# A change to a kernel

A Trainium2 kernel in Tile. Each change is traced through the code before it is run; then its result is given, and at the end why.

## The inputs

From the reference program:

~~~python
D_MODEL = 2048
BATCH = 1
SEQ = 512
DEPTH = 1
D_MIX = D_MODEL
CONV_CH = D_MIX // 2
HEAD_DIM = 64
N_Q_HEADS = (D_MIX - CONV_CH) // HEAD_DIM
N_KV_HEADS = 2
GQA_GROUP = N_Q_HEADS // N_KV_HEADS
ATTN_CH = N_Q_HEADS * HEAD_DIM
KV_CH = N_KV_HEADS * HEAD_DIM
IN_COLS = 2 * CONV_CH + ATTN_CH + 2 * KV_CH
CONV_K = 31
WINDOW = 128
BLOCK = 128
ROT_DIM = HEAD_DIM // 4
ROPE_THETA = 500000.0
EPS = 1e-6
N_KEYS = 128
N_EXPERTS = N_KEYS * N_KEYS
PEER_HEADS = 8
PEER_KEY_DIM = 256
PEER_HALF = PEER_KEY_DIM // 2
PEER_TOPK = 16
PEER_CHUNK = 128
kernel_name = "hymba_conv_swa_peer_layer"
_drawn_inputs = setup_inputs
def setup_inputs(seed: int = 0) -> dict:
    key = jax.random.key(seed)
    ks = jax.random.split(key, 20)
    f32 = jnp.float32
    nrm = lambda k, shape, s: jax.random.normal(k, shape, f32) * s
    positions = jnp.broadcast_to(jnp.arange(SEQ, dtype=jnp.int32)[None, :], (BATCH, SEQ))
    return {
        "x": nrm(ks[0], (BATCH, SEQ, D_MODEL), 1.0),
        "positions": positions,
        "norm1_g": 1.0 + nrm(ks[1], (D_MODEL,), 0.02),
        "w_in": nrm(ks[2], (D_MODEL, IN_COLS), D_MODEL ** -0.5),
        "b_in": nrm(ks[3], (IN_COLS,), 0.02),
        "conv_dw_w": nrm(ks[4], (CONV_K, CONV_CH), CONV_K ** -0.5),
        "conv_dw_b": nrm(ks[5], (CONV_CH,), 0.02),
        "conv_ln_g": 1.0 + nrm(ks[6], (CONV_CH,), 0.02),
        "conv_ln_b": nrm(ks[7], (CONV_CH,), 0.02),
        "q_norm_g": 1.0 + nrm(ks[8], (HEAD_DIM,), 0.02),
        "k_norm_g": 1.0 + nrm(ks[9], (HEAD_DIM,), 0.02),
        "attn_sinks": nrm(ks[10], (N_Q_HEADS,), 0.5),
        "w_out": nrm(ks[11], (D_MIX, D_MODEL), D_MIX ** -0.5),
        "norm2_g": 1.0 + nrm(ks[12], (D_MODEL,), 0.02),
        "peer_w_q": nrm(ks[13], (D_MODEL, PEER_HEADS * PEER_KEY_DIM), D_MODEL ** -0.5),
        "peer_sub_keys": nrm(ks[14], (PEER_HEADS, 2, N_KEYS, PEER_HALF), PEER_HALF ** -0.5),
        "peer_u": nrm(ks[15], (N_EXPERTS, D_MODEL), D_MODEL ** -0.5),
        "peer_v": nrm(ks[16], (N_EXPERTS, D_MODEL), PEER_HEADS ** -0.5),
    }
def setup_inputs(seed=0):
    import zlib
    import numpy as np
    out = dict(_drawn_inputs(seed))
    spreads = {}
    factors = {'norm1_g': 2.872,
     'conv_ln_g': 11.218,
     'conv_ln_b': 12.67,
     'q_norm_g': 6.997,
     'k_norm_g': 6.622,
     'attn_sinks': 119.524,
     'conv_dw_b': 6.376,
     'norm2_g': 5.5}
    for name, (base, spread) in spreads.items():
        noise = np.random.default_rng([zlib.crc32(name.encode()), seed]).standard_normal(out[name].shape)
        drawn = base * np.exp(spread * noise) if base else spread * noise
        out[name] = __import__('jax').numpy.asarray(drawn.astype(out[name].dtype))
    for name, factor in factors.items():
        out[name] = (out[name] * factor).astype(out[name].dtype)
    return out
~~~

## The kernel

This version passes the check below. Parts that the changes do not touch are left out, as marked.

~~~python
import math
from collections import deque
from contextlib import ExitStack
import concourse.bass as bass
import concourse.tile as tile
from concourse import mybir
from concourse._compat import with_exitstack
FT = mybir.dt.float32
FR = mybir.dt.float32r
I32 = mybir.dt.int32
U32 = mybir.dt.uint32
AF = mybir.ActivationFunctionType
OP = mybir.AluOpType
AX = mybir.AxisListType
T, D = 512, 2048
KC = D // 128
NT = T // 128
TD = 352
TA = T - 128
NB = TA - TD
LANES = 128 // NB
SB = 128 // LANES
GT = 16
AHEAD = 9
START = 10
END = 250.0
PUMP = 5.4
CONV_K = 31
HD, NQ = 64, 16
NK, PH, TOPK = 128, 8, 16
EPS = 1e-6
NEG = -1e30
C_N1, C_N2, C_CB, C_LG, C_LB, C_BA, C_BG, C_CW = 0, 16, 32, 40, 48, 56, 64, 72
N_PAR = C_CW + 8 * CONV_K
R_B, R_SK, R_QG, R_KG = 0, 1280, 1296, 1360
N_ROW = 1424
TWO_PI = 2.0 * math.pi
INV_FREQ = [500000.0 ** (-(2.0 * j) / 16.0) for j in range(8)]
def turn_parts():
    from fractions import Fraction
    pi = Fraction(314159265358979323846264338327950288419716939937510582097494459, 10 ** 62)
    left, parts = 1 / (2 * pi), []
    for _ in range(5):
        e = 0
# ... lines 45 to 47 left out
        part = Fraction(n) / Fraction(2) ** e
        parts.append(float(part))
        left -= part
    return parts
@with_exitstack
def hymba_layer(ctx: ExitStack, tc: tile.TileContext, xT, pos, par, row, wi, wo, wq, sk, ut, un, vt, vn,
                out_t, out_r, dbg=None):
    nc = tc.nc
    PS = bass.MemoryType.PSUM
    dbg = dbg or {}
    def dump(name, ap):
        if name in dbg:
            nc.sync.dma_start(dbg[name], ap)
    const = ctx.enter_context(tc.tile_pool(name="const", bufs=1))
    ring = ctx.enter_context(tc.tile_pool(name="ring", bufs=1))
    dram = ctx.enter_context(tc.tile_pool(name="dram", bufs=1, space=bass.MemoryType.DRAM))
    mm = ctx.enter_context(tc.tile_pool(name="mm", bufs=4, space=PS))
    aux = ctx.enter_context(tc.tile_pool(name="aux", bufs=4, space=PS))
    def aux_bank(shape, name):
        return aux.tile(shape, FT, name=name, tag="aux")
    queues = (deque(), deque())
    def later(cost, fn, *a, low=False):
        queues[low].append((cost, fn, a))
    credit = [0.0]
    def pump(us):
        credit[0] = min(credit[0] + us, us)
        for q in queues:
            while q and credit[0] > 0:
                cost, fn, a = q.popleft()
                fn(*a)
                credit[0] -= cost
    def drain(low=True):
        for q in queues[:1 + low]:
            while q:
                _, fn, a = q.popleft()
                fn(*a)
    specs = []
    order = [8, 9, 0, 10, 1, 11, 2, 12, 3, 4, 5, 6, 7]
    for g in order:
        specs += [wi[g, u] for u in range(4)]
    for h in (1, 0):
        for g in range(8):
            specs += [wo[g, 2 * h + u] for u in range(2)]
    for g in range(8):
        specs += [wq[g, u] for u in range(4)]
    def sweep(group):
        return [ut[e, u] for e in range(8 * group, 8 * group + 8) for u in range(2)]
    def fold(group):
        return [vt[group, s, u] for s in range(8) for u in range(2)]
    for g in range(AHEAD):
        specs += sweep(g)
    for g in range(AHEAD, 16):
        specs += sweep(g) + fold(g)
    for g in range(AHEAD):
        specs += fold(g)
    es_raw = ExitStack()
    raws = [(es_raw.enter_context(tc.tile_pool(name="raw0", bufs=1, side="right")), 2)]
    units, nxt = {}, [0, 0]
    def stream(upto):
        while nxt[0] < min(upto, len(specs)):
            i = nxt[0]
            nxt[0] += 1
            raw = raws[-1][0].tile([128, 1024], FT, name="w_raw", bufs=raws[-1][1])
            with tc.high_priority(offset=400 if i >= 4 else 0):
                nc.sync.dma_start(raw, specs[i])
            hi = ring.tile([128, 1024], FR, name="w_hi", bufs=3)
            lo = ring.tile([128, 1024], FR, name="w_lo", bufs=3)
            with tc.high_priority(offset=400):
                nc.scalar.activation(hi, raw, AF.Copy)
                nc.vector.tensor_tensor(lo, raw, hi.bitcast(FT), op=OP.subtract)
            units[i] = (hi, lo)
    def unit(ahead=1):
        i = nxt[1]
        nxt[1] += 1
        stream(i + 1 + ahead)
        return units.pop(i)
    P = const.tile([128, N_PAR], FT, name="par")
    nc.scalar.dma_start(P, par)
    posi = const.tile([128, NT], I32, name="posi")
    nc.scalar.dma_start(posi, pos)
    iof = const.tile([128, 128], FT, name="iof")
    nc.gpsimd.iota(iof, pattern=[[1, 128]], base=0, channel_multiplier=0, allow_small_or_imprecise_dtypes=True)
    dif = const.tile([128, 128], FT, name="dif")
    nc.gpsimd.iota(dif, pattern=[[1, 128]], base=0, channel_multiplier=-1, allow_small_or_imprecise_dtypes=True)
    ident = const.tile([128, 128], FT, name="ident")
    nc.vector.tensor_scalar(ident, dif, 0.0, None, op0=OP.is_equal)
    ones = const.tile([128, 128], FT, name="ones")
    nc.vector.memset(ones, 1.0)
    epsc = const.tile([128, 1], FT, name="epsc")
    nc.vector.memset(epsc, EPS)
    rstd = const.tile([128, T], FT, name="rstd")
    rrow = const.tile([128, NT], FT, name="rrow")
    def par_col(base, c):
        return P[:, base + c:base + c + 1]
    def inv_sqrt(dst, src, scale):
        nc.scalar.activation(dst, src, AF.Sqrt, bias=epsc, scale=scale)
        nc.vector.reciprocal(dst, dst)
    def split(hi, lo, src):
        nc.scalar.activation(hi, src, AF.Copy)
        nc.vector.tensor_tensor(lo, src, hi.bitcast(FT), op=OP.subtract)
    es_mix = ExitStack()
    mixpool = es_mix.enter_context(tc.tile_pool(name="mix", bufs=1, side="right"))
    mix_c = mixpool.tile([128, 8, T], FT, name="mix_c")
    es_a = ExitStack()
    pa_ = es_a.enter_context(tc.tile_pool(name="pa", bufs=1, side="right"))
    es_ma = ExitStack()
    mixpool = es_ma.enter_context(tc.tile_pool(name="mixa", bufs=1, side="right"))
    R = mixpool.tile([128, N_ROW], FT, name="rows")
    cosb = mixpool.tile([128, NT, 8], FT, name="cosb")
    sinb = mixpool.tile([128, NT, 8], FT, name="sinb")
    maskb = mixpool.tile([128, 256], FT, name="maskb")
    nc.vector.tensor_scalar(maskb[:, :128], dif, 0.0, NEG, op0=OP.is_le, op1=OP.mult)
    nc.vector.tensor_scalar(maskb[:, 128:], dif, 0.0, NEG, op0=OP.is_gt, op1=OP.mult)
    def rotary_table():
        MAGIC = 12582912.0
        with tc.tile_pool(name="rot", bufs=1) as rp:
            def t(name):
                return rp.tile([128, NT, 8], FT, name=name)
            posf = rp.tile([128, NT], FT, name="posf")
            nc.vector.tensor_copy(posf, posi)
            ang, a1, a2, p, q, f = (t("r" + str(i)) for i in range(6))
            for j in range(8):
# ... lines 170 to 174 left out
            def to_half(v, magic=MAGIC):
                nc.vector.tensor_scalar(q, v, magic, magic, op0=OP.add, op1=OP.subtract)
                nc.vector.tensor_tensor(v, v, q, op=OP.subtract)
            terms = []
            for i, c in enumerate(turn_parts()):
                terms.append((a1, c))
                if i < 4:
                    terms.append((a2, c))
            nc.vector.memset(f, 0.0)
            for a, c in reversed(terms):
# ... lines 185 to 189 left out
            LIM = 0.49999997
# ... lines 191 to 195 left out
    mix_a = mixpool.tile([128, 8, T], FT, name="mix_a")
    es_xg = ExitStack()
    xgp = es_xg.enter_context(tc.tile_pool(name="xg", bufs=1, side="right"))
    xh = xgp.tile([128, KC, T], FR, name="xh")
    xl = xgp.tile([128, KC, T], FR, name="xl")
    es_x = ExitStack()
    px = es_x.enter_context(tc.tile_pool(name="px", bufs=1, side="right"))
    ssq = px.tile([128, T], FT, name="ssq", bufs=1)
    for c in range(KC):
        if c % 4 == 0:
            stream(c // 4 + 1)
        xr = px.tile([128, T], FT, name="xr", bufs=4)
        nc.sync.dma_start(xr, xT[c])
        nc.scalar.activation(xh[:, c], xr, AF.Copy, scale=par_col(C_N1, c))
        nc.vector.scalar_tensor_tensor(xl[:, c], xr, par_col(C_N1, c), xh[:, c].bitcast(FT), op0=OP.mult,
                                       op1=OP.subtract)
        if c == 0:
            nc.scalar.activation(ssq, xr, AF.Square)
        else:
            sq = px.tile([128, T], FT, name="sq", bufs=2)
            nc.scalar.activation(sq, xr, AF.Square)
            nc.vector.tensor_tensor(ssq, ssq, sq, op=OP.add)
    warm_t = const.tile([128, 1], FT, name="warm")
    def warm(func, src):
        nc.scalar.activation(warm_t, src, func)
    def stat(dst, src, scale, rows, after=None):
        src = src if isinstance(src, (list, tuple)) else [src]
        ps = aux_bank([128, NT], "rowstat")
        for t in range(NT):
            for i, a in enumerate(src):
                nc.tensor.matmul(ps[:, t:t + 1], a[:, t * 128:(t + 1) * 128], ones[:a.shape[0], :1],
                                 start=i == 0, stop=i == len(src) - 1)
        inv_sqrt(rows, ps, scale)
        if after is not None:
            warm(after, rows[:, :1])
        pb = aux_bank([128, T], "stat")
        for t in range(NT):
            nc.tensor.matmul(pb[:, t * 128:(t + 1) * 128], rows[:, t:t + 1].to_broadcast([128, 128]), ident,
                             start=True, stop=True)
        if dst is not None:
            nc.scalar.activation(dst, pb, AF.Copy)
        return pb
    nc.sync.dma_start(R, row.to_broadcast([128, N_ROW]))
    nc.vector.tensor_scalar(R[:, R_QG:R_QG + HD], R[:, R_QG:R_QG + HD], 0.125, None, op0=OP.mult)
    rotary_table()
    stat(rstd, ssq, 1.0 / D, rrow)
    es_x.close()
    def conv_chunk(c, h):
        first = [True]
        def tap(k):
            w = par_col(C_CW, c * CONV_K + k)
            if k == 0:
                nc.vector.tensor_scalar(mix_c[:, c], h[:, :T], w, par_col(C_CB, c), op0=OP.mult, op1=OP.add)
            else:
                nc.vector.scalar_tensor_tensor(mix_c[:, c], h[:, k:k + T], w, mix_c[:, c], op0=OP.mult, op1=OP.add)
        for k in range(CONV_K):
            later(0.66, tap, k, low=True)
    at = ctx.enter_context(ExitStack())
    ap_ = at.enter_context(tc.tile_pool(name="at", bufs=1, side="right"))
    kT = ap_.tile([128, 2, 2, T], FR, name="kT")
    vh = ap_.tile([128, NT, 2, 128], FR, name="vh")
    vl = ap_.tile([128, NT, 2, 128], FR, name="vl")
    def row_group(nb):
        banks = [mm.tile([128, 2, 256], FT, name="mm") for _ in range(2)]
        for u in range(4):
            hi, lo = unit()
            for kc in range(4):
                k = 4 * u + kc
                s = slice(kc * 256, kc * 256 + 256)
                for t in range(NT):
                    o = banks[t // 2][:, t % 2]
                    ts = slice(t * 128, t * 128 + 128)
                    nc.tensor.matmul(o, xh[:, k, ts], hi[:, s], start=k == 0 and t % 2 == 0, stop=False,
                                     skip_group_check=True)
                    nc.tensor.matmul(o, xh[:, k, ts], lo[:, s], start=False, stop=False, skip_group_check=True)
# ... lines 271 to 273 left out
        qr = ap_.tile([128, NT, 4, HD], FT, name="qr", bufs=1)
        for t in range(NT):
            nc.vector.scalar_tensor_tensor(qr[:, t], banks[t // 2][:, t % 2].rearrange("p (h d) -> p h d", h=4),
                                           rrow[:, t:t + 1],
                                           R[:, R_B + nb * 256:R_B + nb * 256 + 256].rearrange("p (h d) -> p h d", h=4),
                                           op0=OP.mult, op1=OP.add)
        return qr
    def norm_rot(qr, nh, gcol):
        q = qr[:, :, :nh]
        n = NT * nh
        sq = ap_.tile([128, NT, 4, HD], FT, name="qsq", tag="sm", bufs=2)
        ss = ap_.tile([128, NT, 4], FT, name="qss", bufs=1)
        nc.scalar.activation(sq[:, :, :nh], q, AF.Square)
        nc.vector.tensor_reduce(ss[:, :, :nh], sq[:, :, :nh], axis=AX.X, op=OP.add)
        inv_sqrt(ss[:, :, :nh], ss[:, :, :nh], 1.0 / HD)
        nc.vector.tensor_tensor(q, q, ss[:, :, :nh, None].to_broadcast([128, NT, nh, HD]), op=OP.mult)
        gr = R[:, None, None, gcol:gcol + HD].to_broadcast([128, NT, nh, HD])
        nc.vector.tensor_tensor(q, q, gr, op=OP.mult)
# ... lines 292 to 294 left out
        tmp = ap_.tile([128, 4, NT, 4, 8], FT, name="rtmp", bufs=1)
        t0, t1, t2, t3 = (tmp[:, i, :, :nh] for i in range(4))
        nc.vector.tensor_tensor(t0, r1, cb, op=OP.mult)
        nc.vector.tensor_tensor(t1, r2, sb, op=OP.mult)
# ... lines 299 to 302 left out
    def do_kv(qr):
# ... lines 304 to 309 left out
        kd = ap_.tile([128, 2, NT, 2, 2, HD], FR, name="kd", tag="qd", bufs=1)
# ... lines 311 to 320 left out
    def do_q(g, qr):
        st = {}
        def prep():
            norm_rot(qr, 4, R_QG)
            qd = ap_.tile([128, NT, 4, 2, HD], FR, name="qd", tag="qd", bufs=1)
            nc.scalar.activation(qd[:, :, :, 0], qr, AF.Copy)
            nc.vector.tensor_tensor(qd[:, :, :, 1], qr, qd[:, :, :, 0].bitcast(FT), op=OP.subtract)
            st["qd"] = qd
            st["qT"] = ap_.tile([128, 4, T], FR, name="qT", bufs=1)
        def trans(h):
            ps = aux_bank([128, T], "qtr")
            for t in range(NT):
                nc.tensor.transpose(ps[:, t * 128:t * 128 + 128],
                                    st["qd"][:, t, h].rearrange("p a d -> p (a d)").bitcast(FT), ident)
            nc.scalar.activation(st["qT"][:, h], ps, AF.Copy)
        def scores(n):
            qT = st["qT"]
            lo = 128 if n == 0 else 0
            sm = ap_.tile([128, 4, 256], FT, name="sm", tag="sm", bufs=2)
            mx = ap_.tile([128, 6, 4], FT, name="mx", bufs=2)
# ... lines 341 to 365 left out
        def pv(n):
            sm, mx, lo = st.pop(n)
            parts = []
            for s in range(lo // 128, 2):
# ... lines 370 to 372 left out
                ph = ap_.tile([128, 4, 128], FR, name="ph", bufs=2)
                pl = ap_.tile([128, 4, 128], FR, name="pl", bufs=2)
                split(ph, pl, ps)
                parts.append((n - 1 + s, ph, pl))
            o = aux_bank([128, 2, 128], "pv")
            todo = []
# ... lines 379 to 382 left out
            for i, (a, b) in enumerate(todo):
                nc.tensor.matmul(o, a, b, start=i == 0, stop=i == len(todo) - 1)
            nc.scalar.activation(mix_a[:, 2 * g:2 * g + 2, n * 128:n * 128 + 128], o, AF.Copy)
        later(3.5, prep)
        for h in range(4):
            later(0.3, trans, h)
        later(1.6, scores, 0)
        for n in range(NT):
            later(0.8, soft, n)
            if n + 1 < NT:
                later(1.6, scores, n + 1)
            later(1.0, pv, n)
    def q_group(g):
        do_q(g, row_group(1 + g))
    lnp = {}
    def ln_add(c):
        if c == 1:
            lnp["s1"] = lnpool.tile([128, T], FT, name="s1")
            nc.vector.tensor_tensor(lnp["s1"], mix_c[:, 0], mix_c[:, 1], op=OP.add)
        elif c:
            nc.vector.tensor_tensor(lnp["s1"], lnp["s1"], mix_c[:, c], op=OP.add)
    def ln_mean():
        ps = aux_bank([128, T], "lnmu")
        nc.tensor.matmul(ps, ones, lnp["s1"], start=True, stop=True)
        lnp["mu"] = lnpool.tile([128, T], FT, name="mu")
        nc.scalar.activation(lnp["mu"], ps, AF.Copy, scale=1.0 / 1024.0)
    def ln_sub(c):
        nc.vector.tensor_tensor(mix_c[:, c], mix_c[:, c], lnp["mu"], op=OP.subtract)
        if c == 0:
            lnp["ss"] = lnpool.tile([128, T], FT, name="lnss")
            nc.scalar.activation(lnp["ss"], mix_c[:, c], AF.Square)
        else:
            sq = lnpool.tile([128, T], FT, name="lnsq", tag="sq2", bufs=2)
            nc.scalar.activation(sq, mix_c[:, c], AF.Square)
            nc.vector.tensor_tensor(lnp["ss"], lnp["ss"], sq, op=OP.add)
    def ln_stat():
        warm(AF.Sqrt, lnp["ss"][:, :1])
        lnp["r"] = stat(None, lnp["ss"], 1.0 / 1024.0, rrow, after=AF.Silu)
    def ln_out(c):
        nc.vector.tensor_tensor(mix_c[:, c], mix_c[:, c], lnp["r"], op=OP.mult)
        nc.scalar.activation(mix_c[:, c], mix_c[:, c], AF.Silu, scale=par_col(C_LG, c), bias=par_col(C_LB, c))
        split(mh[:, c], ml[:, c], mix_c[:, c])
    def glu_group(g):
        banks = [mm.tile([128, T], FT, name="mm") for _ in range(2)]
        for u in range(4):
            hi, lo = unit()
# ... lines 429 to 436 left out
        ta = pa_.tile([128, T], FT, name="ta", bufs=1)
        tg = pa_.tile([128, T], FT, name="tg", bufs=1)
        nc.vector.tensor_tensor(tg, banks[1], rstd, op=OP.mult)
        nc.vector.tensor_tensor(ta, banks[0], rstd, op=OP.mult)
        nc.scalar.activation(tg, tg, AF.Sigmoid, bias=par_col(C_BG, g))
        h = pa_.tile([128, CONV_K - 1 + T], FT, name="h", bufs=2)
        nc.gpsimd.memset(h[:, :CONV_K - 1], 0.0)
        nc.vector.scalar_tensor_tensor(h[:, CONV_K - 1:], ta, par_col(C_BA, g), tg, op0=OP.add, op1=OP.mult)
        conv_chunk(g, h)
    qr = row_group(0)
    later(9.0, do_kv, qr)
    for n in order[1:]:
        if n > 8:
            q_group(n - 9)
        else:
            glu_group(n)
    drain(low=False)
    at.close()
    dump("mix_a", mix_a)
    es_xg.close()
    gat = ctx.enter_context(tc.tile_pool(name="gat", bufs=1))
    rawp = ctx.enter_context(tc.tile_pool(name="rawp", bufs=1))
    es_x1 = ExitStack()
    x1p = es_x1.enter_context(tc.tile_pool(name="x1p", bufs=1))
    x1 = x1p.tile([128, KC, T], FT, name="x1")
    es_lm = ExitStack()
    lm = es_lm.enter_context(tc.tile_pool(name="lm", bufs=1))
    mah = lm.tile([128, 8, T], FR, name="mah")
    mal = lm.tile([128, 8, T], FR, name="mal")
    for c in range(8):
        split(mah[:, c], mal[:, c], mix_a[:, c])
    es_ma.close()
    es_m = ExitStack()
    mp = es_m.enter_context(tc.tile_pool(name="mp", bufs=1, side="right"))
    mh = mp.tile([128, 8, T], FR, name="mh")
    ml = mp.tile([128, 8, T], FR, name="ml")
    lnpool = mp
    def urgent(fn, *a):
        with tc.high_priority(offset=200):
            fn(*a)
    for c in range(8):
        later(0.6, ln_add, c, low=True)
# ... lines 479 to 482 left out
    ssq2 = mp.tile([128, T], FT, name="ssq2")
    def attn_half(c, bank):
        nc.scalar.activation(x1[:, c], bank, AF.Copy)
    def conv_half(c, bank):
        xr = mp.tile([128, T], FT, name="xr2", bufs=2)
        nc.sync.dma_start(xr, xT[c])
        if c < KC - 2:
            nc.vector.tensor_tensor(xr, bank, xr, op=OP.add)
            nc.vector.tensor_tensor(x1[:, c], x1[:, c], xr, op=OP.add)
        else:
            nc.vector.tensor_tensor(x1[:, c], x1[:, c], xr, op=OP.add)
            nc.vector.tensor_tensor(x1[:, c], bank, x1[:, c], op=OP.add)
        if c == 0:
            nc.scalar.activation(ssq2, x1[:, c], AF.Square)
        elif c == KC - 1:
            warm(AF.Sqrt, ssq2[:, :1])
            lnp["sq"] = mp.tile([128, T], FT, name="sq2", tag="sq2", bufs=2)
            nc.scalar.activation(lnp["sq"], x1[:, c], AF.Square)
        else:
            sq = mp.tile([128, T], FT, name="sq2", tag="sq2", bufs=2)
            nc.scalar.activation(sq, x1[:, c], AF.Square)
            nc.vector.tensor_tensor(ssq2, ssq2, sq, op=OP.add)
    def half_product(ah, al, evac, us):
        for g in range(8):
            banks = [mm.tile([128, T], FT, name="mm") for _ in range(2)]
            for u in range(2):
                hi, lo = unit()
                for kc in range(4):
                    k = 4 * u + kc
                    for j in range(2):
                        s = slice(kc * 256 + j * 128, kc * 256 + j * 128 + 128)
                        nc.tensor.matmul(banks[j], hi[:, s], ah[:, k], start=k == 0, stop=False)
                        nc.tensor.matmul(banks[j], hi[:, s], al[:, k], start=False, stop=False)
                        nc.tensor.matmul(banks[j], lo[:, s], ah[:, k], start=False, stop=k == 7)
                pump(us)
            for j in range(2):
                evac(2 * g + j, banks[j])
    half_product(mah, mal, attn_half, 3.3)
    es_lm.close()
    drain()
    for c in range(8):
        ln_out(c)
    dump("mix_c", mix_c)
    raws.append((rawp, 4))
    half_product(mh, ml, conv_half, 0.0)
    dump("x1", x1)
    yrow = gat.tile([128, D], FT, name="yrow", bufs=1)
    YB = dram.tile([NB, D], FT, name="YB")
    XB = dram.tile([NB, D], FT, name="XB")
    YA = dram.tile([128, D], FT, name="YA")
    def y_init(c4):
        ps = aux_bank([128, 512], "yrow")
        for c in range(4):
            nc.tensor.transpose(ps[:, c * 128:c * 128 + 128], x1[:, 4 * c4 + c, TA:], ident)
        nc.scalar.activation(yrow[:, c4 * 512:c4 * 512 + 512], ps, AF.Copy)
    for c4 in range(3):
        y_init(c4)
    stat(rstd, [ssq2, lnp["sq"]], 1.0 / D, rrow)
    y_init(3)
    nc.scalar.dma_start(YA, yrow)
    es_m.close()
    es_a.close()
    es_mix.close()
    es_raw.close()
    xnp = ctx.enter_context(ExitStack())
    np_ = xnp.enter_context(tc.tile_pool(name="xn", bufs=1, side="right"))
    nh = np_.tile([128, KC, T], FR, name="nh")
    nl = np_.tile([128, KC, T], FR, name="nl")
    es_e = ExitStack()
    eg = es_e.enter_context(tc.tile_pool(name="eg", bufs=1, side="right"))
    E1 = eg.tile([128, NT, PH, TOPK], FT, name="E1")
    E2 = eg.tile([128, NT, PH, TOPK], FT, name="E2")
    GA = eg.tile([128, NT, PH, TOPK], FT, name="GA")
    GA3 = gat.tile([128, 128], FT, name="GA3")
    idx = gat.tile([128, 128], I32, name="idx")
    xrow = gat.tile([128, D], FT, name="xrow", bufs=1)
    GB3 = gat.tile([128, SB], FT, name="GB3")
    idxb = gat.tile([128, SB], I32, name="idxb")
    tkp = ctx.enter_context(ExitStack())
    kp = tkp.enter_context(tc.tile_pool(name="tk", bufs=1, side="right"))
    es_t = ExitStack()
    xtp = es_t.enter_context(tc.tile_pool(name="xtp", bufs=1, side="right"))
    for c4 in range(4):
        ps = aux_bank([128, 512], "xrow")
        pb = aux_bank([128, 512], "xrowb")
        py = aux_bank([128, 512], "yrowb")
        for c in range(4 * c4, 4 * c4 + 4):
            tmp = xtp.tile([128, T], FT, name="xn", bufs=2)
            nc.vector.scalar_tensor_tensor(tmp, x1[:, c], par_col(C_N2, c), rstd, op0=OP.mult, op1=OP.mult)
            split(nh[:, c], nl[:, c], tmp)
            nc.tensor.transpose(ps[:, (c % 4) * 128:(c % 4) * 128 + 128], tmp[:, TA:], ident)
            nc.tensor.transpose(pb[:, (c % 4) * 128:(c % 4) * 128 + 128], tmp[:, TA - 128:TA], ident)
            nc.tensor.transpose(py[:, (c % 4) * 128:(c % 4) * 128 + 128], x1[:, c, TA - 128:TA], ident)
        nc.scalar.activation(xrow[:, c4 * 512:c4 * 512 + 512], ps, AF.Copy)
        for src, to in ((pb, XB), (py, YB)):
            xb = xtp.tile([128, 512], FT, name="xb", bufs=1)
            nc.scalar.activation(xb[128 - NB:], src[128 - NB:], AF.Copy)
            nc.scalar.dma_start(to[:, c4 * 512:c4 * 512 + 512], xb[128 - NB:])
    X1 = [dram.tile([128, TD], FT, name=f"X{c}") for c in range(KC)]
    for c in range(KC):
        nc.scalar.dma_start(X1[c], x1[:, c, :TD])
    es_x1.close()
    es_t.close()
    es_q = ExitStack()
    wqp = es_q.enter_context(tc.tile_pool(name="wqp", bufs=1, side="right"))
    hs = {}
    def top16(vals, inds, src, work):
        nc.vector.max(vals[:, 0:8], src)
        nc.vector.max_index(inds[:, 0:8], vals[:, 0:8], src)
        nc.vector.match_replace(work, vals[:, 0:8], src, -3.0e38)
        nc.vector.max(vals[:, 8:16], work)
        nc.vector.max_index(inds[:, 8:16], vals[:, 8:16], work)
    def head_sub(h, qh, ql, kh, kl):
        vv = kp.tile([128, NT, 2, 16], FT, name="vv", bufs=8)
        ii = kp.tile([128, NT, 2, 16], U32, name="ii", bufs=8)
        hs[h] = {"vv": vv, "ii": ii}
        hs[h]["sub"] = []
        st = kp.tile([128, 2, T], FT, name="subT", bufs=1)
        for p in range(2):
            ps = aux_bank([128, T], "subT")
# ... lines 603 to 606 left out
        for tp in range(2):
# ... lines 608 to 612 left out
            sub = kp.tile([128, 2, 2, 128], FT, name="sub", bufs=4)
            nc.scalar.activation(sub, ps, AF.Copy)
            hs[h]["sub"].append(sub)
    def first16(h, t):
        d = hs[h]
        for p in range(2):
            w = kp.tile([128, 128], FT, name="tkw", bufs=2)
            top16(d["vv"][:, t, p], d["ii"][:, t, p], d["sub"][t // 2][:, t % 2, p], w)
    def cands(h):
        d = hs[h]
        vv, ii = d["vv"], d["ii"]
        cand = kp.tile([128, NT, 112], FT, name="cand", bufs=2)
# ... lines 625 to 631 left out
        d["val"] = kp.tile([128, NT, 16], FT, name="val", bufs=2)
        d["ci"] = kp.tile([128, NT, 16], U32, name="ci", bufs=2)
        d["if"] = kp.tile([128, NT, 2, 16], FT, name="iif", bufs=2)
        nc.vector.tensor_copy(d["if"], ii)
    def second16(h, t):
        d = hs[h]
        w = kp.tile([128, 112], FT, name="tkw2", bufs=2)
        top16(d["val"][:, t], d["ci"][:, t], d["cand"][:, t], w)
    def gates(h):
        d = hs[h]
        val = d["val"]
        sm = kp.tile([128, NT], FT, name="gsum", bufs=2)
        e = kp.tile([128, NT, 16], FT, name="gexp", bufs=2)
# ... lines 645 to 650 left out
        it = kp.tile([128, 4, NT, 16], U32, name="dec_i", bufs=1)
        ft = kp.tile([128, 5, NT, 16], FT, name="dec_f", bufs=1)
# ... lines 653 to 666 left out
    def decode(h, half):
        d = hs[h]
        src = d["rc"][:, 2 * half]
        oh = kp.tile([128, NT, 16, 16], FT, name="dec_oh", bufs=1)
        nc.vector.tensor_tensor(oh, iof[:, None, None, 0:16].to_broadcast([128, NT, 16, 16]),
                                src[:, :, :, None].to_broadcast([128, NT, 16, 16]), op=OP.is_equal)
        nc.vector.tensor_tensor(oh, oh, d["if"][:, :, half, None, :].to_broadcast([128, NT, 16, 16]), op=OP.mult)
        dst = (E1, E2)[half]
        nc.vector.tensor_reduce(dst[:, :, h], oh, axis=AX.X, op=OP.add)
    def head_idx(h):
        s = slice(h * 16, h * 16 + 16)
        nc.vector.scalar_tensor_tensor(idx[:, s], E1[:, 3, h], 128.0, E2[:, 3, h], op0=OP.mult, op1=OP.add)
        nc.vector.tensor_copy(GA3[:, s], GA[:, 3, h])
    def head_topk(h):
        for t in range(NT):
            later(2.1, first16, h, t)
        later(0.8, cands, h, low=True)
        for t in range(NT):
            later(1.0, second16, h, t, low=True)
        later(2.5, gates, h, low=True)
        later(3.3, decode, h, 0, low=True)
        later(3.3, decode, h, 1, low=True)
        later(0.2, head_idx, h, low=True)
    def lane_lists():
        ps_ = slice(128 - NB, 128)
        ib = kp.tile([128, 128], I32, name="ib")
        e1 = E1[ps_, 2].rearrange("p h k -> p (h k)")
        e2 = E2[ps_, 2].rearrange("p h k -> p (h k)")
        ga = GA[ps_, 2].rearrange("p h k -> p (h k)")
        nc.vector.scalar_tensor_tensor(ib[ps_], e1, 128.0, e2, op0=OP.mult, op1=OP.add)
        for l in range(LANES):
            nc.scalar.dma_start(idxb[l * NB:l * NB + NB], ib[ps_, l * SB:l * SB + SB])
            nc.scalar.dma_start(GB3[l * NB:l * NB + NB], ga[:, l * SB:l * SB + SB])
    for h in range(PH):
        kr = wqp.tile([128, 2, 128], FT, name="kr", bufs=2)
        nc.sync.dma_start(kr, sk[h])
        kh = wqp.tile([128, 2, 128], FR, name="kh", bufs=2)
        kl = wqp.tile([128, 2, 128], FR, name="kl", bufs=2)
        split(kh, kl, kr)
        banks = [mm.tile([128, T], FT, name="mm") for _ in range(2)]
# ... lines 707 to 716 left out
        qh = wqp.tile([128, 2, T], FR, name="qhh", bufs=1)
        ql = wqp.tile([128, 2, T], FR, name="qhl", bufs=1)
# ... lines 719 to 725 left out
    H = [dram.tile([128, 4, TD], FT, name=f"H{i}") for i in range(32)]
    NCH = TD // GT
    G = dram.tile([16, 128, NCH, 8, GT], FT, name="G")
    pu = ctx.enter_context(tc.tile_pool(name="pu", bufs=1))
    h3 = gat.tile([128, 128 + SB], FT, name="h3")
    rows = {"x": xrow, "y": None}
    STEPS = 2 * (128 + SB)
    def gather(src, k, after):
        if done[0] % 3 < 2:
            g = pu.tile([128, D], FT, name="grow", bufs=2)
        else:
            g = gat.tile([128, D], FT, name="yrow" if src is un else "xrow", bufs=1)
        at = idx[:, k:k + 1] if k < 128 else idxb[:, k - 128:k - 127]
        i = nc.gpsimd.indirect_dma_start(out=g, out_offset=None, in_=src,
                                         in_offset=bass.IndirectOffsetOnAxis(ap=at, axis=0))
        if after is not None:
            tc.add_manual_dep(i.ins, after.ins.name,
                              mybir.DependencyInfo(mybir.DependencyClass.NoSync, mybir.DependencyReason.DATA),
                              reason="spreads the gathers over the dense sweep")
        return g
    def gather_step(n, after):
        k = n % (128 + SB)
        if n < 128 + SB:
            if k == 128:
                rows["x"] = gat.tile([128, D], FT, name="xrow", bufs=1)
# ... lines 751 to 754 left out
            if k % 16 == 15:
                s = slice(k - 15, k + 1)
                w = GA3[:, s] if k < 128 else GB3[:, k - 143:k - 127]
                nc.scalar.activation(h3[:, s], h3[:, s], AF.Gelu)
                nc.vector.tensor_tensor(h3[:, s], h3[:, s], w, op=OP.mult)
        else:
            if k == 0:
                rows["y"] = gat.tile([128, D], FT, name="yrow", bufs=1)
                nc.scalar.dma_start(rows["y"], YA)
            if k == 128:
                nc.scalar.dma_start(out_r[NB:], rows["y"])
                rows["y"] = gat.tile([128, D], FT, name="yrow", bufs=1)
# ... lines 767 to 772 left out
    def gather_until(n, after):
        while done[0] < min(n, STEPS):
            gather_step(done[0], after)
            done[0] += 1
    es_g = ExitStack()
    gpl = []
    def open_gates():
        tkp.close()
        pg = es_g.enter_context(tc.tile_pool(name="pg", bufs=1, side="right"))
        gpl.append(pg)
        gpl.append(pg.tile([128, 3, TD], FT, name="kt"))
    def transposes(t):
        pg, kt = gpl
        n = min(128, TD - t * 128)
        for i, src in enumerate((E1, E2, GA)):
            ps = aux_bank([128, 128], "ktr")
            nc.tensor.transpose(ps, src[:, t].rearrange("p h k -> p (h k)"), ident)
            nc.scalar.activation(kt[:, i, t * 128:t * 128 + n], ps[:, :n], AF.Copy)
    gt = {}
    def dense_gates(q):
        pg, kt = gpl
        c, part = divmod(q, GT // 4)
        if part == 0:
            gt[c] = pg.tile([128, 128, GT], FT, name="gt", bufs=2)
        oh = pg.tile([128, 2, 4, 128], FT, name="oh", bufs=2)
        og = pg.tile([128, 4, 128], FT, name="og", bufs=2)
# ... lines 799 to 801 left out
        for i in range(4):
            nc.scalar.activation(og[:, i], oh[:, 0, i], AF.Copy, scale=kt[:, 2, 4 * q + i:4 * q + i + 1])
        with tc.high_priority(offset=150):
            ps = aux_bank([128, 4, 128], "gps")
            for i in range(4):
# ... lines 807 to 817 left out
    def step(first, us):
        tick[0] += 1
        if tick[0] > START:
            gather_until(int((tick[0] - START) * STEPS / (END - START)) + 1, first)
        pump(us)
    def expert_tile(e, out):
        bank = mm.tile([128, TD], FT, name="mm")
        first = None
        for u in range(2):
            hi, lo = unit()
            for kc in range(8):
                k = 8 * u + kc
                s = slice(kc * 128, kc * 128 + 128)
                m = nc.tensor.matmul(bank, hi[:, s], nh[:, k, :TD], start=k == 0, stop=False)
                first = first or m
                nc.tensor.matmul(bank, hi[:, s], nl[:, k, :TD], start=False, stop=False)
                nc.tensor.matmul(bank, lo[:, s], nh[:, k, :TD], start=False, stop=k == KC - 1)
        nc.scalar.activation(out, bank, AF.Gelu)
        return first
    es_gl = ExitStack()
    glp = es_gl.enter_context(tc.tile_pool(name="glp", bufs=1))
    for e in range(8 * AHEAD):
        if e % 4 == 0:
            gl = glp.tile([128, 4, TD], FT, name="gl", bufs=2)
# ... lines 842 to 849 left out
    mg = ctx.enter_context(tc.tile_pool(name="mg", bufs=1))
    acc = mg.tile([128, KC, TD], FT, name="acc")
    fresh = [True]
    def load_gates(g):
        Gb = mg.tile([128, NCH, 8, GT], FT, name="Gb", bufs=1)
        nc.sync.dma_start(Gb, G[g])
        return Gb
    def new_a(pool):
        return tuple(pool.tile([128, 8, TD], FR, name=n, bufs=1) for n in ("ah", "al"))
    def gated(h, Gb, a, e):
        v = h.rearrange("p (c t) -> p c t", t=GT)
        nc.vector.tensor_tensor(v, v, Gb[:, :, e, :], op=OP.mult)
        split(a[0][:, e], a[1][:, e], h)
    def fold_group(a, us, last=False):
        ah, al = a
        for s in range(8):
            first = None
            banks = [mm.tile([128, TD], FT, name="mm") for _ in range(2)]
            for u in range(2):
                hi, lo = unit()
                for e in range(4):
                    ee = 4 * u + e
                    for j in range(2):
                        ws = slice(e * 256 + j * 128, e * 256 + j * 128 + 128)
                        m = nc.tensor.matmul(banks[j], hi[:, ws], ah[:, ee], start=ee == 0, stop=False)
                        first = first or m
                        nc.tensor.matmul(banks[j], hi[:, ws], al[:, ee], start=False, stop=False)
                        nc.tensor.matmul(banks[j], lo[:, ws], ah[:, ee], start=False, stop=ee == 7)
            for j in range(2):
                c = 2 * s + j
                old = acc[:, c]
                if fresh[0]:
                    old = mg.tile([128, TD], FT, name="hv", bufs=2)
                    nc.sync.dma_start(old, X1[c])
                nc.vector.tensor_tensor(acc[:, c], old, banks[j], op=OP.add)
                if last:
# ... lines 886 to 888 left out
    for g in range(AHEAD, 16):
        Gb = load_gates(g)
        a = new_a(mg)
        for e in range(8):
            h = mg.tile([128, TD], FT, name="hv", bufs=2)
# ... lines 894 to 896 left out
        if g == 15:
            xnp.close()
            pv_ = ctx.enter_context(tc.tile_pool(name="pv", bufs=1, side="right"))
            As = {}
            def prepare(n):
                Gb = load_gates(n)
                As[n] = new_a((pv_, mg)[n % 2])
                for i in range(2):
                    Hb = pv_.tile([128, 4, TD], FT, name="Hb", bufs=2)
                    nc.sync.dma_start(Hb, H[2 * n + i])
                    for e in range(4):
                        later(1.0, gated, Hb[:, e], Gb, As[n], 4 * i + e)
            prepare(0)
            fold_group(a, 1.2)
        else:
            fold_group(a, 0.0)
    for g in range(AHEAD):
# ... lines 914 to 918 left out
    fold_s = mg.tile([128, LANES, NB], FT, name="fold_s")
# ... lines 920 to 924 left out
    yo = pu.tile([128, D], FT, name="grow", bufs=2)
    for c4 in range(4):
# ... lines 927 to 929 left out
        nc.scalar.activation(yo[:NB, cs], ps[:NB], AF.Copy)
    nc.sync.dma_start(out_r[:NB], yo[:NB])
def layout(i):
    import numpy as np
    f = lambda a: np.ascontiguousarray(a)
    x = np.asarray(i["x"])[0]
    d = {}
    d["xT"] = f(x.T.reshape(KC, 128, T))
    d["pos"] = f(np.asarray(i["positions"]).reshape(NT, 128).T)
    w_in, b_in = np.asarray(i["w_in"]), np.asarray(i["b_in"])
    cols = lambda v, n: np.asarray(v).reshape(n, 128).T
    d["par"] = f(np.concatenate([
        cols(i["norm1_g"], 16), cols(i["norm2_g"], 16), cols(i["conv_dw_b"], 8), cols(i["conv_ln_g"], 8),
        cols(i["conv_ln_b"], 8), cols(b_in[:1024], 8), cols(b_in[1024:2048], 8),
        np.asarray(i["conv_dw_w"]).reshape(CONV_K, 8, 128).transpose(2, 1, 0).reshape(128, 8 * CONV_K)], axis=1))
    heads = [h for g in range(4) for h in (2 * g, 2 * g + 1, 8 + 2 * g, 9 + 2 * g)]
    qcols = [c for h in heads for c in range(2048 + 64 * h, 2048 + 64 * h + 64)]
    order = [c for k in range(8) for b in (0, 1024) for c in range(b + 128 * k, b + 128 * k + 128)]
    order += list(range(3072, 3328)) + qcols
    d["row"] = f(np.concatenate([b_in[3072:3328], b_in[qcols], np.asarray(i["attn_sinks"])[heads],
                                 np.asarray(i["q_norm_g"]), np.asarray(i["k_norm_g"])])[None, :])
    def tiles(w, n):
        return f(w.reshape(4, 4, 128, n, 256).transpose(3, 0, 2, 1, 4).reshape(n, 4, 128, 1024))
    d["wi"] = tiles(w_in[:, order], 13)
    w_out = np.asarray(i["w_out"])
    rows = list(range(1024)) + [1024 + 64 * h + j for c in range(8) for h in (c, 8 + c) for j in range(64)]
    d["wo"] = tiles(w_out[rows], 8)
    d["wq"] = tiles(np.asarray(i["peer_w_q"]), 8)
    d["sk"] = f(np.asarray(i["peer_sub_keys"]).transpose(0, 3, 1, 2))
    u, v = np.asarray(i["peer_u"]), np.asarray(i["peer_v"])
    d["ut"] = f(u.reshape(128, 128, 2, 8, 128).transpose(0, 2, 4, 3, 1).reshape(128, 2, 128, 1024))
    d["un"] = f(u)
    d["vt"] = f(v.reshape(16, 2, 4, 128, 8, 256).transpose(0, 4, 1, 3, 2, 5).reshape(16, 8, 2, 128, 1024))
    d["vn"] = f(v)
    return d
def kernel(**inputs):
    import numpy as np
    import concourse.bacc as bacc
    from concourse.bass_utils import run_bass_kernel_spmd
    nc = bacc.Bacc("TRN2", target_bir_lowering=False, num_devices=1)
    arrays = layout(inputs)
    args = [nc.dram_tensor(n, a.shape, mybir.dt.from_np(a.dtype), kind="ExternalInput").ap()
            for n, a in arrays.items()]
    out_t = nc.dram_tensor("out_t", (KC, 128, TD), FT, kind="ExternalOutput").ap()
    out_r = nc.dram_tensor("out_r", (T - TD, D), FT, kind="ExternalOutput").ap()
    with tile.TileContext(nc, schedule_with_timeline_sim=True) as tc:
        hymba_layer(tc, *args, out_t, out_r)
    r = run_bass_kernel_spmd(nc, [arrays], core_ids=[0]).results[0]
    y = np.concatenate([np.asarray(r["out_t"]).reshape(D, TD).T, np.asarray(r["out_r"])], axis=0)
    return np.ascontiguousarray(y)[None]
~~~

## The check

Each version is built for the chip and then run in the instruction-level simulator with its race detector on. The run must end, and the outputs must be finite and agree with the reference within bounds. A version can fail by a data race, a semaphore race, a deadlock, NaN or inf, wrong values, a read of memory that it has not written, or a refusal by the build. The simulator fills memory that was never written with NaN and refuses most reads of bytes that still belong to an earlier tile. Tile gives a tile its slot at its first write; tiles of one tag take their slots in the order in which the code first writes them, while other ready work may be reordered; a deadlock over slots is found when the kernel is built.

## Change 1, to the kernel above

~~~diff
--- before.py
+++ after.py
@@ -25,6 +25,7 @@
 START = 10
 END = 250.0
 PUMP = 5.4
+N_SMALL = 116
 CONV_K = 31
 HD, NQ = 64, 16
 NK, PH, TOPK = 128, 8, 16
@@ -91,9 +92,9 @@
     for g in range(8):
         specs += [wq[g, u] for u in range(4)]
     def sweep(group):
-        return [ut[e, u] for e in range(8 * group, 8 * group + 8) for u in range(2)]
+        return [ut[e] for e in range(8 * group, 8 * group + 8) for _ in range(2)]
     def fold(group):
-        return [vt[group, s, u] for s in range(8) for u in range(2)]
+        return [vt[group, s] for s in range(8) for _ in range(2)]
     for g in range(AHEAD):
         specs += sweep(g)
     for g in range(AHEAD, 16):
@@ -103,13 +104,28 @@
     es_raw = ExitStack()
     raws = [(es_raw.enter_context(tc.tile_pool(name="raw0", bufs=1, side="right")), 2)]
     units, nxt = {}, [0, 0]
+    pair = [None]
     def stream(upto):
         while nxt[0] < min(upto, len(specs)):
             i = nxt[0]
             nxt[0] += 1
-            raw = raws[-1][0].tile([128, 1024], FT, name="w_raw", bufs=raws[-1][1])
-            with tc.high_priority(offset=400 if i >= 4 else 0):
-                nc.sync.dma_start(raw, specs[i])
+            if len(raws) == 1 or (pair[0] is None and i % 2):
+                raw = raws[0][0].tile([128, 1024], FT, name="w_raw", bufs=raws[0][1])
+                with tc.high_priority(offset=400 if i >= 4 else 0):
+                    nc.sync.dma_start(raw, specs[i])
+            else:
+                if i % 2 == 0:
+                    if i >= N_SMALL and i // 2 % 3 == 2:
+                        pair[0] = raws[2].tile([128, 2, 1024], FT, name="w_raw", bufs=1)
+                    else:
+                        pair[0] = raws[1][0].tile([128, 2, 1024], FT, name="w_raw", bufs=raws[1][1])
+                    with tc.high_priority(offset=400):
+                        if i < N_SMALL:
+                            for u in range(2):
+                                nc.sync.dma_start(pair[0][:, u], specs[i + u])
+                        else:
+                            nc.sync.dma_start(pair[0].rearrange("p u c -> p (u c)"), specs[i])
+                raw = pair[0][:, i % 2]
             hi = ring.tile([128, 1024], FR, name="w_hi", bufs=3)
             lo = ring.tile([128, 1024], FR, name="w_lo", bufs=3)
             with tc.high_priority(offset=400):
@@ -523,7 +539,7 @@
     for c in range(8):
         ln_out(c)
     dump("mix_c", mix_c)
-    raws.append((rawp, 4))
+    raws.append((rawp, 2))
     half_product(mh, ml, conv_half, 0.0)
     dump("x1", x1)
     yrow = gat.tile([128, D], FT, name="yrow", bufs=1)
@@ -583,6 +599,7 @@
         nc.scalar.dma_start(X1[c], x1[:, c, :TD])
     es_x1.close()
     es_t.close()
+    raws.append(ctx.enter_context(tc.tile_pool(name="rawq", bufs=1)))
     es_q = ExitStack()
     wqp = es_q.enter_context(tc.tile_pool(name="wqp", bufs=1, side="right"))
     hs = {}
@@ -957,9 +974,9 @@
     d["wq"] = tiles(np.asarray(i["peer_w_q"]), 8)
     d["sk"] = f(np.asarray(i["peer_sub_keys"]).transpose(0, 3, 1, 2))
     u, v = np.asarray(i["peer_u"]), np.asarray(i["peer_v"])
-    d["ut"] = f(u.reshape(128, 128, 2, 8, 128).transpose(0, 2, 4, 3, 1).reshape(128, 2, 128, 1024))
+    d["ut"] = f(u.reshape(128, 128, 2, 8, 128).transpose(0, 4, 2, 3, 1).reshape(128, 128, 2048))
     d["un"] = f(u)
-    d["vt"] = f(v.reshape(16, 2, 4, 128, 8, 256).transpose(0, 4, 1, 3, 2, 5).reshape(16, 8, 2, 128, 1024))
+    d["vt"] = f(v.reshape(16, 2, 4, 128, 8, 256).transpose(0, 4, 3, 1, 2, 5).reshape(16, 8, 128, 2048))
     d["vn"] = f(v)
     return d
 def kernel(**inputs):
~~~

### Trace

**Step 1, the hunks.**
1. `N_SMALL = 116`: a new constant, an index into `specs`.
2. `sweep` and `fold` list `ut[e]` and `vt[group, s]` twice each instead of once per `u`.
3. `stream`: raw tiles become pairs `[128, 2, 1024]` from `raws[1]` (2 slots) or `raws[2]` (1 slot); `pair` carries the tile between two trips; the single form stays on `raws[0]`.
4. `raws.append((rawp, 2))`, formerly 4.
5. A new pool `rawq`, bufs=1, opened after `es_t.close()` and held by `ctx`.
6. `layout`: `ut` becomes [128, 128, 2048], `vt` [16, 8, 128, 2048].
No semaphore and no PSUM tile is touched.

**Step 2, does 116 match the list?** `wi` gives 13·4 = 52, `wo` 2·8·2 = 32 (84), `wq` 8·4 = 32 (116). Index 116 is thus the first `sweep` entry. Every `sweep` or `fold` adds 16, so an even `i` always opens a doubled entry. The constant agrees.

**Step 3, the switch between forms.** The first `half_product` takes units 52 to 67. Unit 67 calls `stream(69)`, so index 68 goes through `raws[0]` while `len(raws) == 1`. After the append, the first `unit()` is 68, with `stream(70)`: i = 69 is odd and `pair[0] is None`, so it takes `raws[0][0]`. That pool closes at `es_raw.close()`, after the second product. i = 70 is even: a pair from `raws[1][0]`, with `specs[70]` and `specs[71]` written to `[:, 0]` and `[:, 1]`. i = 71 reads `pair[0][:, 1]`. Both halves are written before their reads are traced. Nothing is stale here.

**Step 4, the end of the small range.** i = 114 loads `specs[114]` and `specs[115]`, both `wq`. i = 115 uses the second half. i = 116 has 58 % 3 = 1, so `raws[1][0]`, one DMA of `ut[0]`, [128, 2048], into `p (u c)`, also 2048 wide. i = 118 has 59 % 3 = 2, so `raws[2].tile`; `raws[2]` is a bare pool and is used bare. Is it present by then? The `wq` units run after the append of `rawq`, and unit 115 only reaches `stream(117)`. It is present.

**Step 5, the layouts.** For `ut` the reshape axes are (e, m, u, kc, p), and the transpose (0, 4, 2, 3, 1) gives (e, p, u, kc, m). Half u of a partition row is 8·128 columns, equal to the old `ut[e, u]`. For `vt` the axes are (g, u, e, p, s, c), and (0, 4, 3, 1, 2, 5) gives (g, s, p, u, e, c), with half u equal to the old `vt[g, s, u]`. Values agree with the `hi[:, s]` and `hi[:, ws]` slices.

**Step 6, slots of the raw pairs.** Could the one slot in `rawq` block? Pairs go in the order rawp, rawq, rawp, rawp, rawq and so on. Each pair is released when its two `split`-like reads (ACT into `hi`, DVE into `lo`) are done. Those need `w_hi`/`w_lo` slots, three of each, freed by matmuls of earlier units. `unit` asks for one ahead, so at most two are wanted at once. No later pair is needed to free an earlier one. This closes by the order in which `units.pop(i)` consumes them.

**Step 7, operand legality.** `raw = pair[0][:, i % 2]` is a [128, 1024] unit-step SBUF view. ACT Copy and DVE subtract take it, and `raw` and `hi` both start at partition 0. The DMA moves whole rows on 128 partitions. All legal.

**Step 8, does the extra pool fit?** `rawp` stays at 2·8192 = 16384 bytes, as 4·4096 was. `rawq` adds 8192 bytes for the rest of the kernel. The tightest printed place seems to be the loop `for g in range(AHEAD, 16)` before g = 15, where `mg` is open and `xn` is still needed by `expert_tile` (`nh[:, k, :TD]`); `xnp.close()` comes only at `g == 15`.

Bytes per partition, with NB = 32, LANES = 4, SB = 32, NCH = 22:
- `const`: par 320·4 = 1280; iof, dif, ident, ones 2048; rstd 2048; posi, epsc, rrow, warm 40 raw, or 128 when each is rounded to 32. 5416 to 5504.
- `ring`: 6·4096 = 24576.
- `gat`: yrow 8192, xrow 8192, GA3 512, idx 512, GB3 128, idxb 128, h3 160·4 = 640. 18304.
- `rawp`: 16384.
- `rawq`: 8192.
- `pu`: grow 2·8192 = 16384.
- `mg`: acc 16·352·4 = 22528; Gb 22·8·16·4 = 11264; ah and al 2·11264 = 22528; hv 2·1408 = 2816. 59136.
- `xn`: nh and nl 2·16·512·4 = 65536.

Running sum with 5504: 30080, 48384, 64768, 72960, 89344, 148480, 214016. With the unrounded constants: 213928.

The Trainium skill's page "SBUF — State Buffer" gives 224 KiB active on trn2 less a 16 KiB descriptor scratch, about 208 KiB: 212992 bytes. The sum exceeds that by 936 to 1024 bytes. Without `rawq` it was 205824, which fits with 7168 to spare, less than the 8192 added.

**Step 9, can any term be dropped?** `gat`, `rawp`, `rawq` and `pu` are all entered on `ctx` and close at the end. `h3`, `idx`, `GA3`, `GB3` and `idxb` belong to the gather steps, and `yrow`/`xrow` are taken again in `gather`. `Gb`, `ah` and `al` have bufs=1 tags of `mg`, allocated while `nh` and `nl` still feed the experts of g = 9. `glp`, `eg` and `pg` are counted as zero; their closes lie in left-out lines, and any of them still open would only add. Tiles in left-out lines (`gather_step`, `dense_gates`) likewise can only add. The two sides grow towards each other in one partition, so `side="right"` gives no separate space. The excess stands.

**Step 10, the earlier peak.** During the first dense tiles, `glp` (11264) and possibly `kp` (about 36 KiB) sit beside `xn`, `eg`, `pu` and `rawq`, near 204 KiB. The sum cannot be formed exactly because `gates` and `open_gates`' call site are partly left out. It does not alter the finding.

**Step 11, weighing.** Indices, layouts, pair halves and slot order hold, so no race, wrong value or stale read is indicated. The one fault is space: `rawq` takes 8192 bytes where about 7 KiB were free with `mg` and `xn` both live. It would be met while the kernel is built, before any instruction runs. The uncertainty lies in the exact allocator limit, since the margin is about 1 KiB. The forecast is that the build refuses for lack of SBUF.

Verdict before the run: the build refuses it (chance of passing: 17 in 100).

### Result

The version was refused by the build.

~~~text
ValueError: Not enough space for pool "mg" with 58.25 kb per partition, max_allocated=0 in MemoryType.SB. There was 56.59375 kb per partition left
  Pool allocated at kernel.py:867
  line 993, in kernel: hymba_layer(tc, *args, out_t, out_r)
~~~

## Trying a fix

Steps 8 and 9 found this fault. The message's 58.25 kb for "mg" is step 8's 59136 bytes plus the 512 of `fold_s`, and 56.59375 kb is 57952 bytes. The shortage is 1696 bytes. One `hv` slot (1408) and `fold_s` (512) give back 1920.

~~~diff
--- before.py
+++ after.py
@@ -897,5 +897,5 @@
                 old = acc[:, c]
                 if fresh[0]:
-                    old = mg.tile([128, TD], FT, name="hv", bufs=2)
+                    old = mg.tile([128, TD], FT, name="hv", bufs=1)
                     nc.sync.dma_start(old, X1[c])
                 nc.vector.tensor_tensor(acc[:, c], old, banks[j], op=OP.add)
@@ -908,5 +908,5 @@
         a = new_a(mg)
         for e in range(8):
-            h = mg.tile([128, TD], FT, name="hv", bufs=2)
+            h = mg.tile([128, TD], FT, name="hv", bufs=1)
             first = expert_tile(8 * g + e, h)
             gated(h, Gb, a, e)
@@ -934,5 +934,5 @@
         fold_group(As.pop(g), 1.2, last=g == AHEAD - 1)
     gather_until(STEPS, None)
-    fold_s = mg.tile([128, LANES, NB], FT, name="fold_s")
+    fold_s = gat.tile([128, LANES, NB], FT, name="fold_s", tag="GA3")
     nc.vector.tensor_copy(fold_s[:, 0], ident[:, 0:NB])
     for l in range(1, LANES):
~~~

The pool "mg" falls to 57728 bytes, 224 below the room reported, and `rawq` stays. `fold_s` takes the 512-byte slot of `GA3`, whose last printed read is in the first gather pass. With one `hv` slot, each tile must be finished before the next is written; the left-out lines after `h` likely call `gated` within the same trip. If they defer it, the build could find a deadlock. The later pool "pv" needs 33792 bytes in the 65536 that `xn` frees. Chance of passing: 85 in 100.

The patched version passed the check.

The run confirms the space count and that the pools opened later fit as well; on a chip the patched version was not run. The patch cures the fault and keeps `rawq`. It gives up the overlap of two `hv` tiles. The forecast called the use of `h` likely, but the patch's own context lines print `gated(h, Gb, a, e)` in the same trip, and no deadlock came. `par` and `rstd` in `const`, last read in print before `mg` opens, are other places to save.

## Why change 1 failed

The rule is that a pool must fit, at its full size, in what the pools still open leave; it comes from the message, and the skill's figure of about 208 KiB usable agrees. Before the change there was no `rawq`: 66144 bytes would have been left for `mg`, 6496 more than it takes. `rawq` takes 8192 of them and is entered on `ctx`, so it outlives every earlier close.

On a chip. The build refuses this version, so no program exists and nothing reaches a chip.

The trace in hindsight. The forecast was right, by the right cause. Step 8 decided it, with the correct pool, the correct printed pools live beside it and the correct added 8192 bytes.

Step 8 is false in its amounts. "`mg`: ... 59136" omits the printed `fold_s`, 512 bytes. "exceeds that by 936 to 1024 bytes" should be 1696. "7168 to spare" should be 6496. Step 11 carries the same errors in "about 7 KiB" free and a margin of "about 1 KiB". Besides `fold_s`, the other pools come to 155040 bytes if the limit is 212992, against 154880 in the trace; the remaining 160 are not identified by the message.

The result settles the doubt of step 11 about whether the build would refuse, though the message does not print the allocator's total limit. It also shows that step 10's earlier peak was not what stopped the build. Races and values were not run for the version with change 1 alone. Step 6 is false where it gives a pair two reads: each of its two halves has two, so four must be done before the slot is free. Its conclusion stands. The patched version passed the whole check with the new stream and layouts in place, which agrees with the conclusions of steps 2 to 7.

To carry over. When a change adds or enlarges a pool, sum in bytes every open pool at its own opening and at each later opening while it stays open, and count each tile the later pool ever takes, including ones taken far below such as `fold_s`.
